# A change to a kernel

A Trainium2 kernel in Tile. Each change is traced through the code before it is run; then its result is given, and at the end why.

## The inputs

From the reference program:

~~~python
D_MODEL = 1024
BATCH = 1
SEQ = 512
DEPTH = 2
GRID_W = 64
CTX_LEN = 256
EPS = 1e-6
FOURIER_HEADS = 4
FOURIER_HEAD_DIM = D_MODEL // 8
FOURIER_WIDTH = FOURIER_HEADS * FOURIER_HEAD_DIM
HEAD_DIM = 64
N_Q_HEADS = (D_MODEL // 2) // HEAD_DIM
N_KV_HEADS = 2
GQA_GROUP = N_Q_HEADS // N_KV_HEADS
ATTN_WIDTH = N_Q_HEADS * HEAD_DIM
KV_WIDTH = N_KV_HEADS * HEAD_DIM
Q_END = FOURIER_WIDTH + ATTN_WIDTH
IN_WIDTH = Q_END + 2 * KV_WIDTH
MIX_WIDTH = FOURIER_WIDTH + ATTN_WIDTH
WINDOW = 128
BLOCK = 128
ROPE_THETA = 10000.0
POOL_WINDOWS = (2, 4, 8, 16)
POOL_GROUP = D_MODEL // len(POOL_WINDOWS)
FFN_HIDDEN = ((-(-8 * D_MODEL // 3)) + 255) // 256 * 256
N_EVEN = (DEPTH + 1) // 2
N_ODD = DEPTH // 2
kernel_name = "hybrid_fourier_window_pool_dit"
_drawn_inputs = setup_inputs
def setup_inputs(seed: int = 0) -> dict:
    key = jax.random.key(seed)
    ks = jax.random.split(key, 18)
    f32 = jnp.float32
    def nrm(k, shape, s=1.0):
        return s * jax.random.normal(k, shape, f32)
    return {
        'x': nrm(ks[0], (BATCH, SEQ, D_MODEL)),
        'c': nrm(ks[1], (BATCH, D_MODEL)),
        'ctx': nrm(ks[2], (BATCH, CTX_LEN, D_MODEL)),
        'c_ctx': nrm(ks[3], (D_MODEL,)),
        'ada_w': nrm(ks[4], (DEPTH, D_MODEL, 6 * D_MODEL), 0.5 * D_MODEL ** -0.5),
        'ada_b': nrm(ks[5], (DEPTH, 6 * D_MODEL), 0.02),
        'norm_mix_g': 1.0 + nrm(ks[6], (DEPTH, D_MODEL), 0.05),
        'norm_ffn_g': 1.0 + nrm(ks[7], (DEPTH, D_MODEL), 0.05),
        'mix_in_w': nrm(ks[8], (N_EVEN, D_MODEL, IN_WIDTH), D_MODEL ** -0.5),
        'mix_out_w': nrm(ks[9], (N_EVEN, MIX_WIDTH, D_MODEL), MIX_WIDTH ** -0.5),
        'attn_sink': nrm(ks[10], (N_EVEN, N_Q_HEADS), 0.5),
        'pool_w': nrm(ks[11], (N_ODD, len(POOL_WINDOWS), POOL_GROUP, POOL_GROUP), POOL_GROUP ** -0.5),
        'pool_scale': 1.0 + nrm(ks[12], (N_ODD, D_MODEL), 0.1),
        'ffn_w1': nrm(ks[13], (DEPTH, D_MODEL, FFN_HIDDEN), D_MODEL ** -0.5),
        'ffn_w3': nrm(ks[14], (DEPTH, D_MODEL, FFN_HIDDEN), D_MODEL ** -0.5),
        'ffn_w2': nrm(ks[15], (DEPTH, FFN_HIDDEN, D_MODEL), FFN_HIDDEN ** -0.5),
        'final_g': 1.0 + nrm(ks[16], (D_MODEL,), 0.05),
    }
def setup_inputs(seed=0):
    import zlib
    import numpy as np
    out = dict(_drawn_inputs(seed))
    spreads = {}
    factors = {'ctx': 3.798, 'norm_mix_g': 3.625, 'norm_ffn_g': 2.669, 'attn_sink': 8.0}
    for name, (base, spread) in spreads.items():
        noise = np.random.default_rng([zlib.crc32(name.encode()), seed]).standard_normal(out[name].shape)
        drawn = base * np.exp(spread * noise) if base else spread * noise
        out[name] = __import__('jax').numpy.asarray(drawn.astype(out[name].dtype))
    for name, factor in factors.items():
        out[name] = (out[name] * factor).astype(out[name].dtype)
    return out
~~~

## The kernel

This version passes the check below.

~~~python
from contextlib import ExitStack
import concourse.bass as bass
import concourse.tile as tile
from concourse import mybir
from concourse.masks import make_identity
from concourse._compat import with_exitstack
F32 = mybir.dt.float32
F32R = mybir.dt.float32r
BF16 = mybir.dt.bfloat16
AF = mybir.ActivationFunctionType
ALU = mybir.AluOpType
AX = mybir.AxisListType
PSUM = bass.MemoryType.PSUM
P = 128
T = 512
L = 256
KT = 8
D = 1024
NHID = 22
GROUPS = [(0, 8), (8, 8), (16, 6)]
EPS = 1e-6
WINS = (2, 4, 8, 16)
NEG = -1e38
TC_ARGS = {}
@with_exitstack
def kernel_body(
    ctx: ExitStack,
    tc: tile.TileContext,
    xT: bass.AP,
    cond: bass.AP,
    condR: bass.AP,
    ctxT: bass.AP,
    adaP: bass.AP,
    adaR: bass.AP,
    adaB: bass.AP,
    gains: bass.AP,
    sink: bass.AP,
    wa: bass.AP,
    wf: bass.AP,
    wo: bass.AP,
    wp: bass.AP,
    w1: bass.AP,
    w3: bass.AP,
    w2a: bass.AP,
    w2b: bass.AP,
    rope: bass.AP,
    dft: bass.AP,
    band: bass.AP,
    outT: bass.AP,
):
    nc = tc.nc
    cp = ctx.enter_context(tc.tile_pool(name="cp", bufs=1))
    wp_ = ctx.enter_context(tc.tile_pool(name="wp", bufs=3))
    mm = ctx.enter_context(tc.tile_pool(name="mm", bufs=3, space=PSUM))
    fl = ctx.enter_context(tc.tile_pool(name="fl", bufs=1, space=PSUM))
    ss = ctx.enter_context(tc.tile_pool(name="ss", bufs=2, space=PSUM))
    def act(out, in_, func=AF.Copy, **kw):
        return nc.scalar.activation(out=out, in_=in_, func=func, **kw)
    def f32(ap):
        return ap.bitcast(F32)
    cond_sb = cp.tile([P, KT, 2], F32, name="cond_sb")
    nc.sync.dma_start(out=cond_sb, in_=cond)
    h = cp.tile([P, KT, T], F32, name="h")
    for i in range(4):
        nc.sync.dma_start(out=h[:, 2 * i:2 * i + 2, :], in_=xT[:, 2 * i:2 * i + 2, :])
    adaB_sb = cp.tile([P, 2, 48], F32, name="adaB_sb")
    nc.sync.dma_start(out=adaB_sb, in_=adaB)
    g_sb = cp.tile([P, 6, KT], F32, name="g_sb")
    nc.sync.dma_start(out=g_sb, in_=gains)
    sink_sb = cp.tile([P, 8], F32, name="sink_sb")
    nc.sync.dma_start(out=sink_sb, in_=sink)
    ones = cp.tile([P, P], F32, name="ones")
    nc.vector.memset(ones, 1.0)
    eps = cp.tile([P, 1], F32, name="eps")
    nc.vector.memset(eps, EPS)
    ident = cp.tile([P, P], F32, name="ident")
    make_identity(nc, ident)
    identb = cp.tile([P, P], BF16, name="identb")
    nc.vector.tensor_copy(identb, ident)
    mask_f = wp_.tile([P, 2, P], F32, tag="whi", bufs=3, name="mask_f")
    nc.vector.memset(mask_f, 0.0)
    nc.gpsimd.affine_select(out=mask_f[:, 0, :], in_=mask_f[:, 0, :], pattern=[[1, P]],
                            compare_op=ALU.is_ge, fill=NEG, base=0, channel_multiplier=-1)
    nc.gpsimd.affine_select(out=mask_f[:, 1, :], in_=mask_f[:, 1, :], pattern=[[-1, P]],
                            compare_op=ALU.is_ge, fill=NEG, base=0, channel_multiplier=1)
    mask = cp.tile([P, 2, P], BF16, name="mask")
    nc.vector.tensor_copy(mask, mask_f)
    nsink = cp.tile([P, 8], F32, name="nsink")
    nc.vector.tensor_scalar_mul(nsink, sink_sb, -1.0)
    condB = cp.tile([P, D], F32, name="condB")
    nc.sync.dma_start(out=condB, in_=condR)
    act(condB, condB, AF.Silu)
    def raw_tile(n, name):
        return wp_.tile([P, n], F32, tag="raw", bufs=4, name=name)
    alt = {"pool": None, "n": 0}
    def load_split(src, n, name):
        raw = raw_tile(n, name + "_r")
        nc.sync.dma_start(out=raw, in_=src)
        pool, t = wp_, ""
        if alt["pool"] is not None:
            alt["n"] += 1
            if alt["n"] % 2 == 0:
                pool, t = alt["pool"], "2"
        hi = pool.tile([P, n], F32R, tag="whi" + t, bufs=3, name=name + "_h")
        act(hi, raw)
        lo = pool.tile([P, n], F32R, tag="wlo" + t, bufs=3, name=name + "_l")
        nc.vector.tensor_tensor(lo, raw, f32(hi), op=ALU.subtract)
        return hi, lo
    def passes(acc, w, m, start, stop):
        (wh, wl), (mh, ml) = w, m
        nc.tensor.matmul(acc, wh, mh, start=start, stop=False)
        nc.tensor.matmul(acc, wl, mh, start=False, stop=False)
        nc.tensor.matmul(acc, wh, ml, start=False, stop=stop)
    def ada_load(src, alloc):
        units = []
        for u in range(4):
            units.append(alloc())
            nc.sync.dma_start(out=units[-1], in_=src[:, 2 * u:2 * u + 2, :].rearrange("p k c -> p (k c)"))
        return units
    def ada_cols(rows, ps, ps2, nt, ncond):
        act(rows, ps)
        for t in range(nt):
            nc.tensor.transpose(ps2[:, t * P:(t + 1) * P], rows[:, t * P:(t + 1) * P], ident)
        red = cp.tile([P, nt, ncond], F32, tag=f"adared{nt}", bufs=2, name="red")
        v = ps2.rearrange("p (t g c) -> p t c g", t=nt, g=4, c=32)[:, :, 0:ncond, :]
        nc.vector.tensor_reduce(out=red, in_=v, op=ALU.add, axis=AX.X)
        return red
    ada = [cp.tile([P, 48], F32, name=f"ada{l}") for l in range(2)]
    def ada_cols_v(l, t0, n=8):
        for t in range(t0, t0 + n):
            r = raw_tile(1024, "ada_r")
            nc.sync.dma_start(out=r, in_=adaR[48 * l + t])
            nc.vector.scalar_tensor_tensor(out=r, in0=r, scalar=1.0, in1=condB, op0=ALU.mult, op1=ALU.mult,
                                           accum_out=ada[l][:, t:t + 1])
            if t == t0 + n - 1:
                nc.vector.tensor_tensor(ada[l][:, t0:t0 + n], ada[l][:, t0:t0 + n], adaB_sb[:, l, t0:t0 + n],
                                        op=ALU.add)
            yield
    class Norm:
        def __init__(self, pool, n, warm_at=1, sq=("tmp", 8, "tmp", 8), eng=None, direct=1):
            self.pool, self.n, self.warm_at, self.sq, self.eng = pool, n, warm_at, sq, eng
            self.nacc, self.parts = KT - direct, []
        def add(self, kt, src):
            sq, n = self.sq, self.n
            s = self.pool.tile([P, n], F32, tag=sq[0] if kt else sq[2], bufs=sq[1] if kt else sq[3], name="sq")
            if self.warm_at == KT - 1 and kt in (1, 4):
                nc.gpsimd.tensor_tensor(s, src, src, op=ALU.mult)
            else:
                act(s, src, AF.Square)
            if kt == self.warm_at:
                warm = cp.tile([P, 1], F32, tag="warm", bufs=2, name="warm")
                act(warm, s[:, 0:1], AF.Sqrt)
            if kt == 0 or kt >= self.nacc:
                self.parts.append(s)
            else:
                (self.eng or nc.vector).tensor_tensor(self.parts[0], self.parts[0], s, op=ALU.add)
        def rstd(self, evac=False, banks=None):
            n, nb = self.n, self.n // P
            R = 32 * nb
            ps = banks[0] if banks else mm.tile([P, 512], F32, tag="mm", name="nrm_ps")
            for m, src_ in enumerate(self.parts):
                for b in range(nb):
                    nc.tensor.matmul(ps[32 * b:32 * b + 32, 0:P], ones[:, 0:32], src_[:, b * P:(b + 1) * P],
                                     start=(m == 0), stop=(m == len(self.parts) - 1), tile_position=(0, 32 * b))
            std = cp.tile([P, P], F32, tag="std", bufs=2, name="std")
            act(std[:R], ps[:R, 0:P], AF.Sqrt, scale=1.0 / D, bias=eps[:R])
            rs = cp.tile([P, P], F32, tag="std", bufs=2, name="rs")
            nc.vector.reciprocal(out=rs[:R], in_=std[:R])
            bc = banks[1] if banks else mm.tile([P, 512], F32, tag="mm", name="bc_ps")
            for b in range(nb):
                nc.tensor.matmul(bc[:, b * P:(b + 1) * P], ident[:R, 32 * b:32 * b + 1].broadcast_to([R, P]),
                                 rs[:R], start=True, stop=True)
            if not evac:
                return bc[:, :n]
            rstd = self.pool.tile([P, n], F32, tag="Uh" if n == T else "Ul", bufs=1, name="rstd")
            act(rstd, bc[:, :n])
            return rstd
    def norm_apply(pool, src, n, rstd, A, B, hi, lo):
        u = pool.tile([P, n], F32, tag="tmp", bufs=8, name="nrm_u")
        nc.vector.scalar_tensor_tensor(out=u, in0=src, scalar=A, in1=rstd, op0=ALU.mult, op1=ALU.mult)
        act(hi, u, AF.Identity, bias=B)
        nc.vector.scalar_tensor_tensor(out=lo, in0=u, scalar=B, in1=f32(hi), op0=ALU.add, op1=ALU.subtract)
    def scale_cols(l, t0, gi, name):
        a = cp.tile([P, KT], F32, name=name)
        nc.vector.scalar_tensor_tensor(out=a, in0=ada[l][:, t0:t0 + KT], scalar=1.0, in1=g_sb[:, gi, :],
                                       op0=ALU.add, op1=ALU.mult)
        return a
    with ExitStack() as es:
        pa = es.enter_context(tc.tile_pool(name="pa", bufs=1))
        pt = es.enter_context(tc.tile_pool(name="pt", bufs=2))
        def sl(name, n=512, dt=F32, tag="tmp", bufs=8):
            return pt.tile([P, n], dt, tag=tag, bufs=bufs, name=name)
        condS = sl("condS", n=256, tag="gr", bufs=1).rearrange("p (k c) -> p k c", k=KT)
        nc.vector.memset(condS, 0.0)
        act(condS[:, :, 0:2], cond_sb, AF.Silu)
        nx = Norm(pt, T, warm_at=KT - 1)
        for k in range(KT):
            nx.add(k, h[:, k, :])
        rstd_x = nx.rstd(evac=True)
        xn = []
        s1 = ss.tile([P, 1024], F32, tag="s", name="s_kv")
        s2 = ss.tile([P, 1024], F32, tag="s", name="s_cx")
        ctx_sb = [sl("ctx_sb", tag="ft", bufs=4) for _ in range(4)]
        ctx_v = [ctx_sb[k // 2][:, (k % 2) * L:(k % 2 + 1) * L] for k in range(KT)]
        XH = [sl("XH", n=4 * T, dt=F32R, tag="b8", bufs=4).rearrange("p (k t) -> p k t", k=4) for _ in range(2)]
        XL = [sl("XL", n=4 * T, dt=F32R, tag="b8", bufs=4).rearrange("p (k t) -> p k t", k=4) for _ in range(2)]
        perm_sb = pa.tile([P, P], F32, name="perm_sb")
        Ct = sl("Ct", tag="f", bufs=4)
        St = sl("St", tag="f", bufs=4)
        misc = s2[:, 512:1024]
        mcols, nu = [], [0]
        def unit():
            nu[0] += 1
            return raw_tile(512, "ada_q") if nu[0] % 3 == 0 else sl("ada_q", tag="q", bufs=8)
        adau = []
        def ada_rows(units, ps, n):
            for u, r in enumerate(units):
                for k in range(2):
                    kt = 2 * u + k
                    g = kt % 4
                    nc.tensor.matmul(ps[32 * g:32 * g + 32, :], condS[:, kt, :], r[:, k * n:(k + 1) * n],
                                     start=(kt < 4), stop=(kt >= 4), tile_position=(0, 32 * g))
        def modulation(kt):
            ps, ps2 = misc[:, 0:256], misc[:, 256:512]
            ada_rows(adau[kt], ps, 256)
            red = ada_cols(sl("rows", n=256), ps, ps2, 2, 2)
            m = cp.tile([P, 2, 2], F32, name=f"mcol{kt}")
            b = adaB_sb[:, 0, kt:kt + 9:8]
            nc.vector.tensor_tensor(m, red, b.unsqueeze(2).broadcast_to([P, 2, 2]), op=ALU.add)
            a = cp.tile([P, 2], F32, name=f"acol{kt}")
            nc.vector.tensor_scalar(a, m[:, 1, :], 1.0, g_sb[:, 0, kt:kt + 1], op0=ALU.add, op1=ALU.mult)
            mcols.append((a, m))
        wkv = []
        war = []
        def load_kt(kt):
            raw = sl("wa_r", n=774, tag="d3", bufs=8)[:, 0:768]
            adau.append(ada_load(adaP[kt], unit))
            nc.sync.dma_start(out=raw, in_=wa[kt])
            war.append(raw)
        def project_x(kt):
            raw = war[kt]
            a, m = mcols[kt]
            xh, xl = XH[kt // 4][:, kt % 4, :], XL[kt // 4][:, kt % 4, :]
            norm_apply(pt, h[:, kt, :], T, rstd_x, a[:, 0:1], m[:, 0, 0:1], xh, xl)
            xn.append((xh, xl))
            wh = wp_.tile([P, 512], F32R, tag="whi", bufs=3, name="wa_h")
            act(wh, raw[:, 0:512])
            wl = wp_.tile([P, 512], F32R, tag="wlo", bufs=3, name="wa_l")
            nc.vector.tensor_tensor(wl, raw[:, 0:512], f32(wh), op=ALU.subtract)
            if kt % 2 == 0:
                wkv.append([sl("wkv", n=640, dt=F32R, tag="p", bufs=10) for _ in range(2)])
            kh, kl = [t[:, (kt % 2) * 256:(kt % 2) * 256 + 256] for t in wkv[-1]]
            act(kh, raw[:, 512:768])
            nc.vector.tensor_tensor(kl, raw[:, 512:768], f32(kh), op=ALU.subtract)
            accs = [s1[:, 0:512], s1[:, 512:1024]] + qps
            for j in range(6):
                if j < 2:
                    w = (kh[:, j * P:(j + 1) * P], kl[:, j * P:(j + 1) * P])
                else:
                    w = (wh[:, (j - 2) * P:(j - 1) * P], wl[:, (j - 2) * P:(j - 1) * P])
                passes(accs[j], w, (xh, xl), kt == 0, kt == KT - 1)
        def project_ctx(kt):
            a, m = mcols[kt]
            ch, cl = sl("cnh", n=L, dt=F32R, tag="g", bufs=2), sl("cnl", n=L, dt=F32R, tag="f", bufs=4)
            norm_apply(pt, ctx_v[kt], L, rstd_c, a[:, 1:2], m[:, 0, 1:2], ch, cl)
            for j in range(2):
                c0 = (kt % 2) * 256 + j * P
                w = [t[:, c0:c0 + P] for t in wkv[kt // 2]]
                passes(s2[:, j * L:(j + 1) * L], w, (ch, cl), kt == 0 and j == 0, kt == KT - 1 and j == 1)
        g1 = ada_cols_v(0, 16)
        for kt in range(3):
            load_kt(kt)
        modulation(0)
        qps = [mm.tile([P, 512], F32, tag="mm", name=f"q_ps{j}") for j in range(3)]
        qps.append(fl.tile([P, 512], F32, tag="fl", name="q_ps3"))
        modulation(1)
        for kt in range(KT):
            if kt + 3 < KT:
                load_kt(kt + 3)
            if kt + 2 < KT:
                modulation(kt + 2)
            project_x(kt)
            if kt >= 4:
                next(g1)
                next(g1)
            if kt == 3:
                for i in range(4):
                    nc.sync.dma_start(out=ctx_sb[i], in_=ctxT[:, 2 * i:2 * i + 2, :].rearrange("p k t -> p (k t)"))
                nc.sync.dma_start(out=perm_sb, in_=rope[:, 0:P])
                nc.sync.dma_start(out=Ct, in_=rope[:, P:P + 512])
                nc.sync.dma_start(out=St, in_=rope[:, P + 512:P + 1024])
            if kt == 5:
                ncx = Norm(pt, L, sq=("g", 2, "f", 4))
                for k in range(KT):
                    ncx.add(k, ctx_v[k])
                rstd_c = ncx.rstd(evac=True, banks=(misc[:, 0:128], misc[:, 256:512]))
            if kt == 6:
                for k in range(5):
                    project_ctx(k)
        for k in range(5, KT):
            project_ctx(k)
        r0s = []
        for src_ in [s1[:, 0:512]] + qps:
            r0 = sl("r_0", n=640, tag="p", bufs=10)
            act(r0[:, 0:512], src_)
            r0s.append(r0[:, 0:512])
        vt = [sl("vt"), sl("vt", n=L)]
        act(vt[0], s1[:, 512:1024])
        KH = [sl(f"KH{i}", n=774, dt=F32R, tag="d3", bufs=8) for i in range(2)]
        KL = [sl(f"KL{i}", n=774, dt=F32R, tag="d3", bufs=8) for i in range(2)]
        QS = [sl(f"QS{i}", dt=F32R, tag="q", bufs=8) for i in range(8)]
        VS = pa.tile([P, 6, 2, 64], F32, name="VS")
        def rot(r0, sw):
            nc.tensor.matmul(sw, perm_sb, r0, start=True, stop=True)
            t1 = sl("r_t1")
            nc.vector.tensor_tensor(t1, r0, Ct, op=ALU.mult)
            t2 = sl("r_t2")
            nc.vector.tensor_tensor(t2, sw, St, op=ALU.mult)
            r = sl("r_r")
            nc.vector.tensor_tensor(r, t1, t2, op=ALU.add)
            return r
        def split_k(src, c0, n):
            for kv in range(2):
                a, b = slice(64 * kv, 64 * kv + 64), slice(64 - 64 * kv, 128 - 64 * kv)
                act(KH[kv][a, c0:c0 + n], src[a, :])
                act(KH[kv][b, c0:c0 + n], src[a, :])
                nc.vector.tensor_tensor(KL[kv][a, c0:c0 + n], src[a, :], f32(KH[kv][a, c0:c0 + n]), op=ALU.subtract)
                act(KL[kv][b, c0:c0 + n], f32(KL[kv][a, c0:c0 + n]))
        swk = ss.tile([P, 1024], F32, tag="s", name="swk_ps")
        kr = rot(r0s[0], swk[:, 0:512])
        split_k(kr, 0, 512)
        act(vt[1], s2[:, 256:512])
        split_k(s2[:, 0:256], 512, 256)
        for j in range(4):
            if j % 2 == 0:
                sw2 = ss.tile([P, 1024], F32, tag="s", name="sw_ps")
            qr = rot(r0s[1 + j], sw2[:, (j % 2) * 512:(j % 2 + 1) * 512])
            for kv in range(2):
                a, b = slice(64 * kv, 64 * kv + 64), slice(64 - 64 * kv, 128 - 64 * kv)
                q = QS[4 * kv + j]
                act(q[a, :], qr[a, :])
                nc.vector.tensor_tensor(q[b, :], qr[a, :], f32(q[a, :]), op=ALU.subtract)
        for c in range(2):
            n = 4 if c == 0 else 2
            vp = mm.tile([P, 512], F32, tag="mm", name="v_ps")
            for b in range(n):
                nc.tensor.transpose(vp[:, b * P:(b + 1) * P], vt[c][:, b * P:(b + 1) * P], ident)
            act(VS[:, 4 * c:4 * c + n, :, :].rearrange("p b k d -> p (b k d)"), vp[:, :n * P])
        dh, dl = [], []
        for c0, n in ((0, 772), (772, 774)):
            dr = raw_tile(n, "dft_r")
            nc.sync.dma_start(out=dr, in_=dft[:, c0:c0 + n])
            a = sl("dh", n=774, dt=F32R, tag="d3", bufs=8)
            act(a[:, :n], dr)
            b = sl("dl", n=774, dt=F32R, tag="d3", bufs=8)
            nc.vector.tensor_tensor(b[:, :n], dr, f32(a[:, :n]), op=ALU.subtract)
            dh.append(a)
            dl.append(b)
        def dcon(t, c0, n, rows=P):
            return (dh[t][:rows, c0:c0 + n], dl[t][:rows, c0:c0 + n])
        CD, SD = dcon(0, 0, P), dcon(0, P, P)
        CE = [dcon(0, 256 + 258 * i, 258) for i in range(2)]
        SO = [dcon(1, 258 * i, 258) for i in range(2)]
        RW = dcon(1, 516, 258, rows=2)
        def fourier_in(i):
            fh, flo = load_split(wf[i], 1024, "wf")
            fp = fl.tile([P, 512], F32, tag="fl", name="f_ps")
            for kt in range(KT):
                s_ = slice(kt * P, (kt + 1) * P)
                passes(fp, (fh[:, s_], flo[:, s_]), xn[kt], kt == 0, kt == KT - 1)
            f = sl("f_sb", tag="f", bufs=4)
            act(f, fp)
            return f
        def fourier_dft(i, f):
            U = sl("U", n=514, tag="ft", bufs=4)
            nc.vector.memset(U[:, 257:259], 0.0)
            nc.vector.tensor_copy(U[:, 0:257:256], f[:, 0:257:256])
            nc.vector.tensor_tensor(U[:, 1:256], f[:, 1:256], f[:, 511:256:-1], op=ALU.add)
            nc.vector.tensor_tensor(U[:, 259:514], f[:, 1:256], f[:, 511:256:-1], op=ALU.subtract)
            uh = sl("Uh", n=514, dt=F32R, tag="Uh", bufs=1)
            act(uh, U)
            ul = sl("Ul", n=514, dt=F32R, tag="Ul", bufs=1)
            nc.vector.tensor_tensor(ul, U, f32(uh), op=ALU.subtract)
            gp = fl.tile([P, 512], F32, tag="fl", name="g_ps")
            for b in range(4):
                c0 = (0, 128, 258, 386)[b]
                passes(gp[:, b * P:(b + 1) * P], (uh[:, c0:c0 + P], ul[:, c0:c0 + P]), CD if b < 2 else SD, True, True)
            gh = sl("gh", dt=F32R, tag="g", bufs=2)
            gl = sl("gl", dt=F32R, tag="g", bufs=2)
            act(gh, gp)
            nc.vector.tensor_tensor(gl, gp, f32(gh), op=ALU.subtract)
            yield
            gq = fl.tile([P, 512], F32, tag="fl", name="gr_ps")
            passes(gq[0:2, 0:P], (uh[:, 256:258], ul[:, 256:258]), CD, True, True)
            rr = sl("rr", n=256, dt=F32R, tag="gr", bufs=1)
            rh, rl = rr[:, 0:P], rr[:, P:256]
            act(rh[0:2], gq[0:2, 0:P])
            nc.vector.tensor_tensor(rl[0:2], gq[0:2, 0:P], f32(rh[0:2]), op=ALU.subtract)
            yield
            ep = fl.tile([P, 512], F32, tag="fl", name="e_ps")
            for b in range(2):
                c = slice(b * P, (b + 1) * P)
                passes(ep[:, 0:258], (gh[:, c], gl[:, c]), CE[b], b == 0, False)
            passes(ep[:, 0:258], (rh[0:2], rl[0:2]), RW, False, True)
            e = sl("e_sb", n=258, tag="ft", bufs=4)
            act(e, ep[:, 0:258])
            yield
            op = fl.tile([P, 512], F32, tag="fl", name="o_ps")
            for b in range(2):
                c = slice((2 + b) * P, (3 + b) * P)
                passes(op[:, 0:258], (gh[:, c], gl[:, c]), SO[b], b == 0, b == 1)
            y = sl("y_sb", tag="ft", bufs=4)
            nc.vector.tensor_tensor(y[:, 0:256], e[:, 0:256], op[:, 0:256], op=ALU.subtract)
            nc.vector.tensor_tensor(y[:, 511:255:-1], e[:, 1:257], op[:, 1:257], op=ALU.add)
            act(YH[:, i, :], y)
            nc.gpsimd.tensor_tensor(YL[:, i, :], y, f32(YH[:, i, :]), op=ALU.subtract)
            yield
        YH, YL, OH, OL = [sl(nm_, n=4 * T, dt=F32R, tag="b8", bufs=4).rearrange("p (k t) -> p k t", k=4)
                          for nm_ in ("YH", "YL", "OH", "OL")]
        def attn_scores(kv, i):
            blocks = [b for b in (i - 1, i, i + 1) if 0 <= b < 4]
            nb = len(blocks)
            b0 = blocks[0]
            lo_, hi_ = 512 - nb * P, 768
            nm = sl("nm", n=4, tag="nm", bufs=4)
            sm = sl("sm", n=4, tag="sm", bufs=4)
            Ps = []
            for j in range(4):
                hd = 4 * kv + j
                q = QS[hd][:, i * P:(i + 1) * P]
                sp = ss.tile([P, 1024], F32, tag="s", name="s_ps")
                for c, (k0, n) in ((lo_, (b0 * P, nb * P)), (512, (512, 256))):
                    nc.tensor.matmul(sp[:, c:c + n], q, KH[kv][:, k0:k0 + n], start=True, stop=False)
                    nc.tensor.matmul(sp[:, c:c + n], q, KL[kv][:, k0:k0 + n], start=False, stop=(c == 512))
                masks = [(b, 0 if b < i else 1) for b in blocks if b != i]
                for mi, (b, which) in enumerate(masks):
                    c = lo_ + (b - b0) * P
                    nc.tensor.matmul(sp[:, c:c + P], identb, mask[:, which, :], start=False,
                                     stop=(mi == len(masks) - 1))
                mx = sl("mx", n=1, tag="mx", bufs=4)
                nc.vector.tensor_reduce(out=mx, in_=sp[:, lo_:hi_], op=ALU.max, axis=AX.X)
                nc.vector.tensor_scalar(nm[:, j:j + 1], mx, -0.125, nsink[:, hd:hd + 1], op0=ALU.mult, op1=ALU.min)
                p = sl("p", n=640, tag="p", bufs=10)
                act(p[:, :hi_ - lo_], sp[:, lo_:hi_], AF.Exp, scale=0.125, bias=nm[:, j:j + 1],
                    accum_out=sm[:, j:j + 1])
                Ps.append(p)
                step()
            return Ps, nm, sm
        def attn_recip(kv, nm, sm):
            d4 = sl("d4", n=4, tag="d4", bufs=2)
            nc.vector.tensor_tensor(d4, nm, sink_sb[:, 4 * kv:4 * kv + 4], op=ALU.add)
            e4 = sl("e4", n=4, tag="e4", bufs=2)
            act(e4, d4, AF.Exp)
            s4 = sl("s4", n=4, tag="s4", bufs=2)
            nc.vector.tensor_tensor(s4, sm, e4, op=ALU.add)
            r4 = sl("r4", n=4, tag="r4", bufs=4)
            nc.vector.reciprocal(out=r4, in_=s4)
            return r4
        def attn_out(i, pk):
            blocks = [b for b in (i - 1, i, i + 1) if 0 <= b < 4]
            Ps = [t[0] for t in pk]
            kbs = blocks + [4, 5]
            ops = mm.tile([P, 512], F32, tag="mm", name="pv_ps")
            for n, kb in enumerate(kbs):
                ths = []
                for kv in range(2):
                    tp = mm.tile([P, 512], F32, tag="mm", name="t_ps")
                    for j in range(4):
                        nc.tensor.transpose(tp[:, j * P:(j + 1) * P], Ps[kv][j][:, n * P:(n + 1) * P], ident)
                    th = sl("th")
                    act(th, tp)
                    ths.append(th)
                for kv in range(2):
                    a = slice(64 * kv, 64 * kv + 64)
                    nc.tensor.matmul(ops[a, :], VS[:, kb, kv, :], ths[kv], start=(n == 0), stop=(n == len(kbs) - 1),
                                     tile_position=(0, 64 * kv))
                step()
            rp = mm.tile([P, 512], F32, tag="mm", name="rb_ps")
            r4 = [attn_recip(kv, pk[kv][1], pk[kv][2]) for kv in range(2)]
            for j in range(4):
                for kv in range(2):
                    nc.tensor.matmul(rp[64 * kv:64 * kv + 64, j * P:(j + 1) * P],
                                     r4[kv][:, j:j + 1].broadcast_to([P, 64]), ident, start=True, stop=True,
                                     tile_position=(0, 64 * kv))
            rb = sl("rb")
            act(rb, rp)
            o = sl("o")
            nc.vector.tensor_tensor(o, ops, rb, op=ALU.mult)
            ov = o.rearrange("p (j t) -> p j t", j=4)
            oh = OH[:, :, i * P:(i + 1) * P]
            act(oh, ov)
            nc.vector.tensor_tensor(OL[:, :, i * P:(i + 1) * P], ov, f32(oh), op=ALU.subtract)
        def mix_part(dt, half, mh, ml):
            wh, wl = load_split(wo[dt][:, half * 512:half * 512 + 512], 512, "wo")
            acc = (fl if half == 0 else mm).tile([P, 512], F32, tag="fl" if half == 0 else "mm", name="mo_ps")
            for k in range(4):
                s_ = slice(k * P, (k + 1) * P)
                passes(acc, (wh[:, s_], wl[:, s_]), (mh[:, k, :], ml[:, k, :]), k == 0, k == 3)
                if k == 3:
                    nc.vector.scalar_tensor_tensor(out=h[:, dt, :], in0=acc, scalar=ada[0][:, 16 + dt:17 + dt],
                                                   in1=h[:, dt, :], op0=ALU.mult, op1=ALU.add)
                yield
        def filler():
            us = []
            for n in range(4):
                us.append(fourier_in(n))
                yield
            for n in range(4):
                yield from fourier_dft(n, us[n])
            for dt in range(KT):
                yield from mix_part(dt, 0, YH, YL)
        def ada_filler():
            for t0 in (24, 32):
                yield from ada_cols_v(0, t0)
        fill, fill2, nstep = filler(), ada_filler(), [0]
        def step():
            next(fill, None)
            nstep[0] += 1
            if nstep[0] % 2 == 0:
                next(fill2, None)
        pend = None
        for i in range(4):
            p0 = attn_scores(0, i)
            if pend is not None:
                attn_out(*pend)
            pend = (i, (p0, attn_scores(1, i)))
        attn_out(*pend)
        for _ in fill:
            pass
        for _ in fill2:
            pass
        nrm = Norm(pt, T)
        for dt in range(KT):
            for _ in mix_part(dt, 1, OH, OL):
                pass
            nrm.add(dt, h[:, dt, :])
        rstd = nrm.rstd()
    pf = ctx.enter_context(tc.tile_pool(name="pf", bufs=2))
    alt["pool"] = pf
    def sf(name, n=512, dt=F32, tag="tmp", bufs=8):
        return pf.tile([P, n], dt, tag=tag, bufs=bufs, name=name)
    def ada_filler1():
        for l, t0 in ((0, 40), (1, 0), (1, 8), (1, 16), (1, 24), (1, 32), (1, 40)):
            yield from ada_cols_v(l, t0)
    fill3 = ada_filler1()
    def ffn(l, rstd):
        A = scale_cols(l, 32, 2 + l, f"Af{l}")
        nrm = Norm(pf, T)
        hn = []
        for kt in range(KT):
            hh, hl = sf("hnh", dt=F32R, tag="hn", bufs=16), sf("hnl", dt=F32R, tag="hn", bufs=16)
            norm_apply(pf, h[:, kt, :], T, rstd, A[:, kt:kt + 1], ada[l][:, 24 + kt:25 + kt], hh, hl)
            hn.append((hh, hl))
        for gi, (j0, nj) in enumerate(GROUPS):
            a = []
            for j in range(j0, j0 + nj):
                wA = load_split(w1[l, j], 1024, "w1")
                wB = load_split(w3[l, j], 1024, "w3")
                hp = ss.tile([P, 1024], F32, tag="s", name="h_ps")
                for kt in range(KT):
                    s_ = slice(kt * P, (kt + 1) * P)
                    for m, w in enumerate((wA, wB)):
                        passes(hp[:, m * 512:(m + 1) * 512], (w[0][:, s_], w[1][:, s_]), hn[kt], kt == 0, kt == KT - 1)
                si = sf("si")
                act(si, hp[:, 0:512], AF.Silu)
                av = sf("av")
                nc.vector.tensor_tensor(av, si, hp[:, 512:1024], op=ALU.mult)
                ah, al = sf("ah", dt=F32R, tag="a", bufs=20), sf("al", dt=F32R, tag="a", bufs=20)
                act(ah, av)
                nc.vector.tensor_tensor(al, av, f32(ah), op=ALU.subtract)
                a.append((ah, al))
                if l == 0:
                    for _ in range(3):
                        next(fill3, None)
            for dt in range(KT):
                src = w2a[l, gi, dt] if gi < 2 else w2b[l, dt]
                wh, wl = load_split(src, nj * P, "w2")
                acc = mm.tile([P, 512], F32, tag="mm", name="w2_ps")
                for j in range(nj):
                    s_ = slice(j * P, (j + 1) * P)
                    passes(acc, (wh[:, s_], wl[:, s_]), a[j], j == 0, j == nj - 1)
                nc.vector.scalar_tensor_tensor(out=h[:, dt, :], in0=acc, scalar=ada[l][:, 40 + dt:41 + dt],
                                               in1=h[:, dt, :], op0=ALU.mult, op1=ALU.add)
                if gi == len(GROUPS) - 1:
                    nrm.add(dt, h[:, dt, :])
        return nrm.rstd()
    rstd = ffn(0, rstd)
    bh = pf.tile([P, 4, 536], F32R, tag="bh", bufs=1, name="bh")
    bl = pf.tile([P, 4, 16], F32R, tag="bl", bufs=1, name="bl")
    for g in range(4):
        br = raw_tile(536, "band_r")
        nc.sync.dma_start(out=br, in_=band[:, 536 * g:536 * g + 536])
        act(bh[:, g, :], br)
        for c, o in ((0, 0), (8, 384)):
            nc.vector.tensor_tensor(bl[:, g, c:c + 8], br[:, o:o + 8], f32(bh[:, g, o:o + 8]), op=ALU.subtract)
    A1 = scale_cols(1, 8, 1, "Am1")
    G1 = cp.tile([P, KT], F32, name="G1")
    nc.vector.tensor_tensor(G1, ada[1][:, 16:24], g_sb[:, 5, :], op=ALU.mult)
    nrm = Norm(pf, T, sq=("sq", 3, "sqa", 1), eng=nc.gpsimd, direct=4)
    spans = ((0, 0, 256, 0, 0, 0), (3, 256, 512, 136, 504, 8), (1, 120, 264, 392, 0, 0), (2, 248, 392, 392, 0, 0))
    pw, xs = [], []
    def pool_in(g):
        for kt in (2 * g, 2 * g + 1):
            xh, xl = sf("pxh", dt=F32R, tag="hn", bufs=16), sf("pxl", dt=F32R, tag="hn", bufs=16)
            norm_apply(pf, h[:, kt, :], T, rstd, A1[:, kt:kt + 1], ada[1][:, kt:kt + 1], xh, xl)
            xs.append((xh, xl))
    def pool_z(g):
        if g % 2 == 0:
            pw.append(load_split(wp[g // 2], 1024, "wp"))
        wph, wpl = pw[-1]
        zp = ss.tile([P, 1024], F32, tag="s", name="z_ps")
        zs = []
        for half in range(2):
            for b in range(2 * half, 2 * half + 2):
                acc = zp[:, b * 256:(b + 1) * 256]
                for k in range(2):
                    c0 = (g % 2) * 512 + k * 256
                    w = (wph[:, c0:c0 + 256], wpl[:, c0:c0 + 256])
                    x_ = [t[:, b * P:(b + 1) * P] for t in xs[2 * g + k]]
                    passes(acc, x_, w, k == 0, k == 1)
            zh, zl = sf("zh", dt=F32R, tag="a", bufs=20), sf("zl", dt=F32R, tag="a", bufs=20)
            act(zh, zp[:, half * 512:half * 512 + 512])
            nc.vector.tensor_tensor(zl, zp[:, half * 512:half * 512 + 512], f32(zh), op=ALU.subtract)
            zs.append((zh, zl))
        return zs
    def pool_band(g, zs):
        for t in range(2):
            dt = 2 * g + t
            acc = mm.tile([P, 512], F32, tag="mm", name="pl_ps")
            for b, t0, t1, o0, e0, eo in spans:
                zh, zl = [z_[:, (b % 2) * 256 + t * P:(b % 2) * 256 + t * P + P] for z_ in zs[b // 2]]
                bm = bh[:, g, o0:o0 + t1 - t0]
                nc.tensor.matmul(acc[:, t0:t1], zh, bm, start=(b == 0), stop=False)
                if b in (0, 3):
                    nc.tensor.matmul(acc[:, e0:e0 + 8], zh, bl[:, g, eo:eo + 8], start=False, stop=False)
                nc.tensor.matmul(acc[:, t0:t1], zl, bm, start=False, stop=(b == 2))
            nc.vector.scalar_tensor_tensor(out=h[:, dt, :], in0=acc, scalar=G1[:, dt:dt + 1],
                                           in1=h[:, dt, :], op0=ALU.mult, op1=ALU.add)
            nrm.add(dt, h[:, dt, :])
    pool_in(0)
    pool_in(1)
    zg = pool_z(0)
    for g in range(4):
        if g + 2 < 4:
            pool_in(g + 2)
        zn = pool_z(g + 1) if g < 3 else None
        pool_band(g, zg)
        zg = zn
    rstd = ffn(1, nrm.rstd())
    for kt in range(KT):
        o = sf("fo", tag="fo", bufs=4)
        nc.vector.scalar_tensor_tensor(out=o, in0=h[:, kt, :], scalar=g_sb[:, 4, kt:kt + 1], in1=rstd,
                                       op0=ALU.mult, op1=ALU.mult)
        nc.sync.dma_start(out=outT[kt], in_=o)
def _host_layout(i):
    import numpy as np
    f = np.float32
    c_ = np.ascontiguousarray
    def kt_major(a):
        return c_(a.reshape(-1, P, a.shape[-1]).transpose(1, 0, 2))
    def unit(a):
        k, m = a.shape
        return c_(a.reshape(k // P, P, m // P, P).transpose(2, 1, 0, 3)).reshape(m // P, P, k)
    def cols(a):
        return c_(a.reshape(-1, P).T)
    o = {}
    o["xT"] = kt_major(i["x"][0].T)
    o["cond"] = c_(np.stack([cols(i["c"][0]), cols(i["c_ctx"])], axis=-1))
    o["condR"] = c_(np.broadcast_to(i["c"][0][None, :], (P, D)))
    o["ctxT"] = kt_major(i["ctx"][0].T)
    aw = i["ada_w"]
    a0 = aw[0].reshape(KT, P, 6144).transpose(1, 0, 2)
    o["adaP"] = c_(np.stack([np.concatenate(
        [a0[:, :, P * q:P * q + P], a0[:, :, 1024 + P * q:1024 + P * q + P]], axis=2) for q in range(KT)]))
    o["adaR"] = c_(aw.transpose(0, 2, 1)).reshape(96, P, D)
    o["adaB"] = c_(i["ada_b"].reshape(2, 48, P).transpose(2, 0, 1))
    o["gains"] = c_(np.stack([cols(i["norm_mix_g"][0]), cols(i["norm_mix_g"][1]), cols(i["norm_ffn_g"][0]),
                              cols(i["norm_ffn_g"][1]), cols(i["final_g"]), cols(i["pool_scale"][0])], axis=1))
    o["sink"] = c_(np.broadcast_to(i["attn_sink"][0][None, :], (P, 8)))
    w = i["mix_in_w"][0]
    qc = []
    for j in range(4):
        qc += [w[:, 512 + 64 * j:576 + 64 * j], w[:, 768 + 64 * j:832 + 64 * j]]
    o["wa"] = c_(np.concatenate(qc + [w[:, 1024:1152], w[:, 1152:1280]], axis=1)).reshape(KT, P, 768)
    o["wf"] = unit(w[:, 0:512])
    m = i["mix_out_w"][0]
    rows = [m[0:512]]
    for j in range(4):
        rows += [m[512 + 64 * j:576 + 64 * j], m[768 + 64 * j:832 + 64 * j]]
    o["wo"] = unit(np.concatenate(rows, axis=0))
    pw = i["pool_w"][0].reshape(2, 2, 2, P, 256)
    o["wp"] = c_(pw.transpose(0, 3, 1, 2, 4)).reshape(2, P, 1024)
    o["w1"] = c_(np.stack([unit(i["ffn_w1"][l]) for l in range(2)]))
    o["w3"] = c_(np.stack([unit(i["ffn_w3"][l]) for l in range(2)]))
    w2 = i["ffn_w2"]
    o["w2a"] = c_(np.stack([np.stack([unit(w2[l][1024 * g:1024 * g + 1024]) for g in range(2)]) for l in range(2)]))
    o["w2b"] = c_(np.stack([unit(w2[l][2048:]) for l in range(2)]))
    t = np.arange(T)
    inv = (f(10000.0) ** (-np.arange(16, dtype=f) / f(16))).astype(f)
    ang = np.concatenate([(t // 64).astype(f)[:, None] * inv[None], (t % 64).astype(f)[:, None] * inv[None]], axis=1)
    cosv, sinv = np.cos(ang).astype(f), np.sin(ang).astype(f)
    d = np.arange(P) % 64
    sign = np.where(d % 2 == 0, f(-1), f(1))
    perm = np.zeros((P, P), f)
    perm[np.arange(P), np.arange(P) ^ 1] = 1
    o["rope"] = c_(np.concatenate([perm, cosv[:, d // 2].T, sinv[:, d // 2].T * sign[:, None]], axis=1).astype(f))
    dd = np.outer(np.arange(P), np.arange(P)) % P
    cd, sd = np.cos(2 * np.pi * dd / P), np.sin(2 * np.pi * dd / P)
    nk = np.outer(np.arange(257), np.arange(258)) % T
    ce, so = np.cos(2 * np.pi * nk / T) / 256, np.sin(2 * np.pi * nk / T) / 256
    rw = np.zeros((P, 258))
    rw[0] = ce[256]
    o["dft"] = c_(np.concatenate([cd, sd, ce[0:P], ce[P:256], so[0:P], so[P:256], rw], axis=1).astype(f))
    bands = []
    for w_ in WINS:
        lo, hi = np.clip(t - w_ // 2, 0, T), np.clip(t + w_ // 2, 0, T)
        inside = (t[:, None] >= lo[None, :]) & (t[:, None] < hi[None, :])
        m_ = np.where(inside, 1.0 / (hi - lo)[None, :], 0.0) - np.eye(T)
        bands += [m_[0:128, 0:136], np.zeros((P, 120)), m_[384:512, 376:512], m_[128:256, 120:264]]
    o["band"] = c_(np.concatenate(bands, axis=1).astype(f))
    return o
def kernel(**inputs):
    import numpy as _np
    import concourse.bacc as _bacc
    import concourse.tile as _tile
    from concourse import mybir as _mybir
    from concourse.bass_utils import run_bass_kernel_spmd as _run
    host = _host_layout({k: _np.asarray(v) for k, v in inputs.items()})
    nc = _bacc.Bacc("TRN2", target_bir_lowering=False, num_devices=1)
    arrays, args = {}, []
    for name, a in host.items():
        arrays[f"in_{name}_dram"] = a
        args.append(nc.dram_tensor(f"in_{name}_dram", a.shape, _mybir.dt.from_np(a.dtype), kind="ExternalInput").ap())
    args.append(nc.dram_tensor("out_0_dram", (KT, P, T), _mybir.dt.from_np(_np.dtype("float32")),
                               kind="ExternalOutput").ap())
    with _tile.TileContext(nc, **TC_ARGS) as tc:
        kernel_body(tc, *args)
    r = _run(nc, [arrays], core_ids=[0])
    got = r.results[0]["out_0_dram"]
    return _np.ascontiguousarray(got.reshape(D, T).T).reshape(1, T, D)
~~~

## The check

Each version is built for the chip and then run in the instruction-level simulator with its race detector on. The run must end, and the outputs must be finite and agree with the reference within bounds. A version can fail by a data race, a semaphore race, a deadlock, NaN or inf, wrong values, a read of memory that it has not written, or a refusal by the build. The simulator fills memory that was never written with NaN and refuses most reads of bytes that still belong to an earlier tile. Tile gives a tile its slot at its first write; tiles of one tag take their slots in the order in which the code first writes them, while other ready work may be reordered; a deadlock over slots is found when the kernel is built. The race detector takes semaphore waits and drains, with what follows from them, as order. Queue order serves between TensorE's matmuls and transposes, except in the row-tile case below; on another engine it does not order a compute instruction's write after an earlier compute instruction's read, whatever the distance. It also counts as data races, when nothing orders them, two engines on one PSUM bank and 32-partition quadrant, reads included; two matmuls from different row tiles of one tiling mode into one bank and quadrant; and two Pool instructions in which different Q7 cores both read or both write the same 16 partitions, the cores being counted from each operand's start partition. A wait on an engine's compute instruction covers its earlier compute instructions. Most reads of SBUF or PSUM bytes last written under another tensor's name are refused, padding included.

## Change 1, to the kernel above

~~~diff
--- before.py
+++ after.py
@@ -31,6 +31,7 @@
     condR: bass.AP,
     ctxT: bass.AP,
     adaP: bass.AP,
+    adaQ: bass.AP,
     adaR: bass.AP,
     adaB: bass.AP,
     gains: bass.AP,
@@ -69,7 +70,7 @@
     nc.sync.dma_start(out=g_sb, in_=gains)
     sink_sb = cp.tile([P, 8], F32, name="sink_sb")
     nc.sync.dma_start(out=sink_sb, in_=sink)
-    ones = cp.tile([P, P], F32, name="ones")
+    ones = cp.tile([P, 32], F32, name="ones")
     nc.vector.memset(ones, 1.0)
     eps = cp.tile([P, 1], F32, name="eps")
     nc.vector.memset(eps, EPS)
@@ -90,6 +91,9 @@
     condB = cp.tile([P, D], F32, name="condB")
     nc.sync.dma_start(out=condB, in_=condR)
     act(condB, condB, AF.Silu)
+    condS = cp.tile([P, KT, 32], F32, name="condS")
+    nc.vector.memset(condS, 0.0)
+    act(condS[:, :, 0:2], cond_sb, AF.Silu)
     def raw_tile(n, name):
         return wp_.tile([P, n], F32, tag="raw", bufs=4, name=name)
     alt = {"pool": None, "n": 0}
@@ -117,6 +121,13 @@
             units.append(alloc())
             nc.sync.dma_start(out=units[-1], in_=src[:, 2 * u:2 * u + 2, :].rearrange("p k c -> p (k c)"))
         return units
+    def ada_rows(units, ps, n):
+        for u, r in enumerate(units):
+            for k in range(2):
+                kt = 2 * u + k
+                g = kt % 4
+                nc.tensor.matmul(ps[32 * g:32 * g + 32, :], condS[:, kt, :], r[:, k * n:(k + 1) * n],
+                                 start=(kt < 4), stop=(kt >= 4), tile_position=(0, 32 * g))
     def ada_cols(rows, ps, ps2, nt, ncond):
         act(rows, ps)
         for t in range(nt):
@@ -160,7 +171,7 @@
             ps = banks[0] if banks else mm.tile([P, 512], F32, tag="mm", name="nrm_ps")
             for m, src_ in enumerate(self.parts):
                 for b in range(nb):
-                    nc.tensor.matmul(ps[32 * b:32 * b + 32, 0:P], ones[:, 0:32], src_[:, b * P:(b + 1) * P],
+                    nc.tensor.matmul(ps[32 * b:32 * b + 32, 0:P], ones, src_[:, b * P:(b + 1) * P],
                                      start=(m == 0), stop=(m == len(self.parts) - 1), tile_position=(0, 32 * b))
             std = cp.tile([P, P], F32, tag="std", bufs=2, name="std")
             act(std[:R], ps[:R, 0:P], AF.Sqrt, scale=1.0 / D, bias=eps[:R])
@@ -190,9 +201,6 @@
         pt = es.enter_context(tc.tile_pool(name="pt", bufs=2))
         def sl(name, n=512, dt=F32, tag="tmp", bufs=8):
             return pt.tile([P, n], dt, tag=tag, bufs=bufs, name=name)
-        condS = sl("condS", n=256, tag="gr", bufs=1).rearrange("p (k c) -> p k c", k=KT)
-        nc.vector.memset(condS, 0.0)
-        act(condS[:, :, 0:2], cond_sb, AF.Silu)
         nx = Norm(pt, T, warm_at=KT - 1)
         for k in range(KT):
             nx.add(k, h[:, k, :])
@@ -213,13 +221,6 @@
             nu[0] += 1
             return raw_tile(512, "ada_q") if nu[0] % 3 == 0 else sl("ada_q", tag="q", bufs=8)
         adau = []
-        def ada_rows(units, ps, n):
-            for u, r in enumerate(units):
-                for k in range(2):
-                    kt = 2 * u + k
-                    g = kt % 4
-                    nc.tensor.matmul(ps[32 * g:32 * g + 32, :], condS[:, kt, :], r[:, k * n:(k + 1) * n],
-                                     start=(kt < 4), stop=(kt >= 4), tile_position=(0, 32 * g))
         def modulation(kt):
             ps, ps2 = misc[:, 0:256], misc[:, 256:512]
             ada_rows(adau[kt], ps, 256)
@@ -447,11 +448,11 @@
                 step()
             return Ps, nm, sm
         def attn_recip(kv, nm, sm):
-            d4 = sl("d4", n=4, tag="d4", bufs=2)
+            d4 = sl("d4", n=4, tag="d4", bufs=1)
             nc.vector.tensor_tensor(d4, nm, sink_sb[:, 4 * kv:4 * kv + 4], op=ALU.add)
-            e4 = sl("e4", n=4, tag="e4", bufs=2)
+            e4 = sl("e4", n=4, tag="e4", bufs=1)
             act(e4, d4, AF.Exp)
-            s4 = sl("s4", n=4, tag="s4", bufs=2)
+            s4 = sl("s4", n=4, tag="s4", bufs=1)
             nc.vector.tensor_tensor(s4, sm, e4, op=ALU.add)
             r4 = sl("r4", n=4, tag="r4", bufs=4)
             nc.vector.reciprocal(out=r4, in_=s4)
@@ -510,13 +511,21 @@
             for dt in range(KT):
                 yield from mix_part(dt, 0, YH, YL)
         def ada_filler():
-            for t0 in (24, 32):
-                yield from ada_cols_v(0, t0)
+            for n in range(4):
+                units = ada_load(adaQ[n], lambda: raw_tile(1024, "ada_r"))
+                yield
+                ps = fl.tile([P, 512], F32, tag="fl", name="ada_ps")
+                ada_rows(units, ps, 512)
+                ps2 = fl.tile([P, 512], F32, tag="fl", name="ada_ps2")
+                red = ada_cols(sl("rows"), ps, ps2, 4, 1)
+                t0 = 24 + 4 * n
+                nc.vector.tensor_tensor(ada[0][:, t0:t0 + 4], red[:, :, 0], adaB_sb[:, 0, t0:t0 + 4], op=ALU.add)
+                yield
         fill, fill2, nstep = filler(), ada_filler(), [0]
         def step():
             next(fill, None)
             nstep[0] += 1
-            if nstep[0] % 2 == 0:
+            if nstep[0] % 4 == 0:
                 next(fill2, None)
         pend = None
         for i in range(4):
@@ -672,6 +681,7 @@
     a0 = aw[0].reshape(KT, P, 6144).transpose(1, 0, 2)
     o["adaP"] = c_(np.stack([np.concatenate(
         [a0[:, :, P * q:P * q + P], a0[:, :, 1024 + P * q:1024 + P * q + P]], axis=2) for q in range(KT)]))
+    o["adaQ"] = c_(np.stack([a0[:, :, 3072 + 512 * n:3584 + 512 * n] for n in range(4)]))
     o["adaR"] = c_(aw.transpose(0, 2, 1)).reshape(96, P, D)
     o["adaB"] = c_(i["ada_b"].reshape(2, 48, P).transpose(2, 0, 1))
     o["gains"] = c_(np.stack([cols(i["norm_mix_g"][0]), cols(i["norm_mix_g"][1]), cols(i["norm_ffn_g"][0]),
~~~

### Trace

**Step 1. The diff in order.**
- A new DRAM argument `adaQ` goes between `adaP` and `adaR`.
- `ones` shrinks from [P,128] to [P,32], and `rstd` now uses `ones` whole.
- `condS` moves from pool `pt`, tag "gr", to its own [P,8,32] tile in `cp`.
- `ada_rows` moves out to the body's scope with the same text.
- `d4`, `e4` and `s4` drop from two buffers to one.
- `ada_filler` stops using `ada_cols_v` on VectorE. It now loads four "raw" tiles of 1024 per trip and multiplies on TensorE into two "fl" PSUM tiles, for four trips of two yields each.
- `step` calls `fill2` on every fourth step instead of every second.
- The host adds `adaQ`, stacking `a0` columns 3072+512n to 3584+512n.

**Step 2. Argument order and layout.** `kernel` appends arguments in the order of `host`. `o["adaQ"]` is set between `o["adaP"]` and `o["adaR"]`, which matches the signature. `adaQ[n]` is [128,8,512], so `src[:, 2*u:2*u+2, :]` flattens to [128,1024], the shape of a raw tile. Column 3072+512n is ada tile 24+4n, and `t0 = 24 + 4 * n` with n = 0..3 covers 24..39, the same range as the old `(24, 32)`. Values line up.

**Step 3. `ones` and `condS`.** Is anything else reading `ones` beyond 32 columns? Only `rstd` reads it, and it used `ones[:, 0:32]` before. `condS` is memset whole, then columns 0:2 of each k are written from `cond_sb`, which was loaded at the top. The 32 columns feed PSUM rows 32g to 32g+31, as before. Both closed.

**Step 4. Space.** The old total is near the limit, so it is added up in bytes per partition with 32-byte padding.
- `cp` held about 25184 and `wp_` 40960 (raw 16384, whi and wlo 24576).
- `pa` held 3584.
- `pt` held 142464: tmp 16384, gr 1024, ft 8320, b8 32768, f 8192, q 16384, d3 24832, p 25600, g 4096, Uh and Ul 4160, small tags 704.
- The sum is 212192, against about 208 KiB.

The change adds 1024 (`condS`) and 64 (`adared4`, two buffers), and removes 384 (`ones`) and 96 (`d4`, `e4`, `s4`). "gr" stays because `rr` uses it with n=256. The new total is 212800, which leaves next to nothing of the about 208 KiB. It fits, narrowly.

**Step 5. Single-buffered `d4`, `e4`, `s4`.** Can kv=1 block on kv=0? For kv=0, `d4` is read by `act(e4, d4, AF.Exp)`, `e4` by the `s4` add, and `s4` by the reciprocal into `r4`, which has four buffers. Nothing in that chain needs kv=1. Each slot frees by itself, so this only costs time.

**Step 6. The new arithmetic.** `ada_rows(units, ps, 512)` fills a [128,512] bank over four column tiles, which are different quadrants, each accumulating kt=g then kt=g+4. `ada_cols` copies `ps` into `rows`, transposes four 128-blocks into `ps2`, and sums the four groups of 32 for condition 0. `red[:, :, 0]` is [P,4] and matches the bias slice. For the two "fl" tiles, `ps` is last read by `act(rows, ps)`, and `ps2` is first written by the transposes that read `rows`. One slot suffices within this pair.

**Step 7. Which steps run which segment.** Each `fourier_in` gives one yield and each `fourier_dft` gives four. So `fill` call numbers are 1–4 for the projections, 5–20 for the transforms, and 21 onward for `mix_part`, four per `dt`. `fill2` runs at nstep 4, 8, 12 and so on:
- nstep 4 loads n=0, nstep 8 computes n=0;
- nstep 12 loads n=1, nstep 16 computes n=1;
- nstep 20 loads n=2, nstep 24 computes n=2;
- nstep 28 loads n=3, nstep 32 computes n=3.

There are 32 steps from `attn_scores` and 4+5+5+4 = 18 from `attn_out`, 50 in all, so every one of these is reached inside the attention loop.

**Step 8. Does a compute segment find "fl" mid-accumulation?** `mix_part` with half 0 holds its "fl" `acc` across yields at k=0,1,2. At nstep 24, fill call 24 is dt=0, k=3, which issues the evacuating `scalar_tensor_tensor` before its yield. At nstep 32 it is dt=2, k=3. The alignment by four keeps "fl" ready to be released there, so no tile of the tag is left open.

**Step 9. Who holds the "raw" slots between load and compute?** The tag has `bufs=4`, and `ada_load` with `raw_tile(1024, "ada_r")` takes all four at once. They are freed only by the matmuls of the following compute segment.

First trip: taken at nstep 4 after `fourier_in(3)` has taken its own raw; steps 5–8 run `fourier_dft`, which uses no raw tile; freed by the compute at nstep 8. The second trip, nstep 12 to 16, is also clean.

Third trip: the four units are first written at nstep 20. At nstep 21, fill call 21 enters `mix_part(0, 0, YH, YL)`, which begins with `load_split(wo[dt]...)`, and that takes `raw = raw_tile(n, name + "_r")`, a fifth "raw" tile. The compute for n=2 comes only at nstep 24.

**Step 10. Can reordering free a slot?** The units precede `wo_r` in code order on the tag, so they hold all four slots. `wo_r` needs one of them released, which needs an `ada_rows` matmul for n=2. That matmul writes `ps`, tag "fl", `bufs=1`. In the order of "fl", the `mo_ps` accumulator of dt=0 (nstep 21) precedes `ps` (nstep 24). So `ps` waits until `acc` is written, used and released. The first write to `acc` is `passes(acc, (wh..., wl...))`, whose operands are split from `wo_r`.

The cycle is `wo_r` → release of a unit → matmul into `ps` → release of `acc` → `wh`, `wl` → `wo_r`. Other ready work can move, but none of these five can: first writes of one tag keep code order, and neither tag has a spare slot. The fourth trip repeats it, with the load at nstep 28 and `mix_part(2)` at nstep 29.

**Step 11. Weighing.** Layout, space, arithmetic and the one-buffer statistics all close. The slot cycle across "raw" and "fl" holds on every schedule that keeps first writes in code order within a tag, and it would be met when the kernel is built, before any value is computed. The forecast is a deadlock over tile slots.

Verdict before the run: it deadlocks (chance of passing: 4 in 100).

### Result

The version deadlocked.

~~~text
DeadlockException: Deadlock detected!
Tile p_1683 (needed by I-1684, InstActivation from kernel.py::59) is waiting for a slot of tag 'p' (without tag= or offset=, a tile's tag is its name) of pool 'pt' (bufs=10); all of that tag's slots are held by p_1244, p_1282, p_1301, p_1325, p_1531, p_1569, p_1588, p_1612, p_1646, p_1668.
Tile s_ps_1875 (needed by I-1876, InstMatmult from kernel.py::434) is waiting for a slot of tag 's' of pool 'ss' (bufs=2); all of that tag's slots are held by s_ps_1673, s_ps_1688.
Tile wo_r_1648 (needed by I-1649, InstDMACopy from kernel.py::102) is waiting for a slot of tag 'raw' of pool 'wp' (bufs=4); all of that tag's slots are held by ada_r_1626, ada_r_1628, ada_r_1630, ada_r_1632.
If the tiles on a line above must be live at the same time, raise bufs= for their tag or give some of them another tag.
  line 746, in kernel: with _tile.TileContext(nc, **TC_ARGS) as tc:
~~~

## Trying a fix

Steps 9 and 10 found it: `wo_r_1648`, tag 'raw', is the tile written at nstep 21, and its holders `ada_r_1626`, `ada_r_1628`, `ada_r_1630` and `ada_r_1632` are the nstep 20 units. The lines for `p_1683` and `s_ps_1875` are likely followers. Removing the yield between load and matmuls breaks the cycle.

~~~diff
--- before.py
+++ after.py
@@ -514,5 +514,4 @@
             for n in range(4):
                 units = ada_load(adaQ[n], lambda: raw_tile(1024, "ada_r"))
-                yield
                 ps = fl.tile([P, 512], F32, tag="fl", name="ada_ps")
                 ada_rows(units, ps, 512)
~~~

Each trip now loads and multiplies in one call, at nsteps 4, 8, 12 and 16, so no other "raw" or "fl" write falls between. There fill calls 4, 8, 12 and 16 have evacuated their "fl" tiles, and `mix_part` starts only at 21. Space is unchanged. A risk left is `rows`, written before the `th` tiles of an `attn_out` that must free "p" slots, but its operands need no attention result. A second hidden fault seems unlikely. Chance of passing: 89 in 100.

The patched version passed the check.

The pass confirms that loading and multiplying in one call removes the slot cycle, and that the single-buffered `d4`, `e4` and `s4`, the space and the values hold in the simulator; it was not run on a chip. The patch cures the fault for the check and keeps the TensorE path. It gives up the load written four steps before its matmuls. The printed code shows no second place to mend.

## Why change 1 failed

The rule is Tile's slot order: first writes of one tag keep code order. A deadlock follows when tiles held across a yield fill their tag, the other generator next needs a slot of that tag, and releasing the held tiles needs a slot that the other generator takes first and frees only after it has got the slot it waits for. Before the change, `yield from ada_cols_v(0, t0)` took one raw tile per yield. VectorE read it at once against `condB`, with no "fl" tile, so nothing held over a yield waited for `mix_part`.

On a chip. The build stops while the instructions are being ordered, so no program exists and nothing reaches a chip.

The trace in hindsight. Step 10 decided it, on step 9's slot count, and both hold. Recounted: fill calls 1–4 and 5–20 come before `mix_part`; in the failing version the third load falls at nstep 20, `wo_r` at 21 and the compute at 24.

The space sum recounts to 212800 bytes, of about 208 KiB.

The trace left out that `rows` stands before the `th` tiles of `attn_out(1)` in "tmp", while the transposes of that call must free `p` tiles. That likely explains the `p` and `s` lines. The failing build never reached a run, so values and the one-buffer statistics were first tested by the patched version, together. In it `rows` still precedes `th` tiles, but its inputs wait for no `mix_part`.

To carry over. When interleaved generators hold tiles across a yield, list every tag the other generator takes before the resume, and check whether releasing the held tiles needs a slot that the other generator takes first and can free only once it gets a slot that the held tiles occupy.
